# A change to a kernel

A Trainium2 kernel in raw Bass. Each change is traced through the code before it is run; then its result is given, and at the end why.

## The inputs

From the reference program:

~~~python
D_MODEL = 1024
BATCH = 1
SEQ = 256
DEPTH = 2
CHUNK = 64
N_MIXERS = 4
Q_BLOCK = 128
EPS = 1e-6
GMLP_CHUNK = 128
GMLP_WIDTH = 1024
GMLP_GROUPS = 8
GMLP_GROUP_DIM = GMLP_WIDTH // GMLP_GROUPS
DIFF_HEADS = 8
DIFF_HEAD_DIM = 64
DIFF_V_DIM = 2 * DIFF_HEAD_DIM
FOX_HEADS = 16
FOX_HEAD_DIM = 64
RNN_WIDTH = 1280
RNN_BLOCKS = 16
RNN_BLOCK_DIM = RNN_WIDTH // RNN_BLOCKS
RNN_CONV = 4
RGLRU_C = 8.0
D_FF = 2816
FFN_CONV = 3
REL_BUCKETS = 32
REL_MAX_DIST = 128
N_A = (DEPTH - 0 + N_MIXERS - 1) // N_MIXERS
N_B = (DEPTH - 1 + N_MIXERS - 1) // N_MIXERS
N_C = (DEPTH - 2 + N_MIXERS - 1) // N_MIXERS
N_D = (DEPTH - 3 + N_MIXERS - 1) // N_MIXERS
N_A_2 = DEPTH // 2
N_B_2 = DEPTH - N_A_2
POOL_WINDOWS = (2, 4, 8, 16)
POOL_GROUPS = len(POOL_WINDOWS)
GC = D_MODEL // POOL_GROUPS
N_HEADS = 16
HEAD_DIM = D_MODEL // N_HEADS
D_FF_2 = 4 * D_MODEL
_drawn_inputs = setup_inputs
def setup_inputs(seed=0):
    out = dict(first_inputs(seed))
    for name, value in second_inputs(seed + 1).items():
        if name != "x":
            out[name + "_2"] = value
    return out
def setup_inputs(seed=0):
    import zlib
    import numpy as np
    out = dict(_drawn_inputs(seed))
    spreads = {}
    factors = {'ffn_conv_b': 4.173, 'kv_norm_g_2': 2.983}
    for name, (base, spread) in spreads.items():
        noise = np.random.default_rng([zlib.crc32(name.encode()), seed]).standard_normal(out[name].shape)
        drawn = base * np.exp(spread * noise) if base else spread * noise
        out[name] = __import__('jax').numpy.asarray(drawn.astype(out[name].dtype))
    for name, factor in factors.items():
        out[name] = (out[name] * factor).astype(out[name].dtype)
    return out
~~~

## The kernel

This version passes the check below. Parts that the changes do not touch are left out, as marked.

~~~python
import math
from contextlib import ExitStack
import numpy as np
import concourse.bass as bass
from concourse import mybir
F32 = mybir.dt.float32
F32R = mybir.dt.float32r
ALU = mybir.AluOpType
ACT = mybir.ActivationFunctionType
AX = mybir.AxisListType
P = 128
T = 256
D = 1024
DT = D // P
NB = 4
# ... lines 16 to 18 left out
FI = FT // 2
F2 = 4096
MI = F2 // P // 2
UNIT = 16 * P
RAW = 3
CUT = 3
LAG = 2
TURN = 6
HD = 64
QK_SCALE = HD ** -0.5
LAMBDA_INIT = 0.8 - 0.6 * math.exp(-0.3)
WINDOWS = (2, 4, 8, 16)
PAD = 16
# ... lines 32 to 34 left out
KEYS = 3 * P
U_GMLP = 0
U_FFN0 = U_GMLP + 12
U_DIFF = U_FFN0 + 3 * FI
U_FFN1 = U_DIFF + 16
U_POOL = U_FFN1 + 3 * FI
U_MLP0 = U_POOL + 1
U_STICK = U_MLP0 + 2 * MI
U_MLP1 = U_STICK + 16
UNITS = U_MLP1 + 2 * MI
J_START, J_GMLP, J_FFN0, J_DIFF, J_FFN1, J_POOL, J_MLP0, J_STICK, J_MLP1 = range(-1, 8)
COLS = {}
# ... lines 47 to 50 left out
    COLS[_name] = _at
    _at += _n
NCOL = _at
# ... lines 54 to 57 left out
def norm_col(layer, n):
    return COLS["norm_g"] + (4 * layer + n) * DT
def build(nc, xT, cols, rows, ws, wsT, rel_bias, onehot, line_dram, lines_dram, out):
    ctx = ExitStack()
    with ctx:
        def sb(name, shape, dt=F32):
            return ctx.enter_context(nc.sbuf_tensor(name, shape, dt))
        def sem(name):
            return ctx.enter_context(nc.semaphore(name))
# ... lines 67 to 70 left out
        a_hi = sb("a_hi", [P, DT, T], F32R)
        a_lo = sb("a_lo", [P, DT, T], F32R)
        b_hi = sb("b_hi", [P, DT, T], F32R)
        b_lo = sb("b_lo", [P, DT, T], F32R)
        o_hi_t = sb("o_hi_t", [P, DT, T], F32R)
        o_lo_t = sb("o_lo_t", [P, DT, T], F32R)
        sq = sb("sq", [P, NB, 2 * T])
        sd1 = sb("sd1", [P, T])
        rs1 = sb("rs1", [P, T])
        sd2 = sb("sd2", [P, T + 2])
        rs2 = sb("rs2", [P, T + 2])
        prm = sb("prm", [P, NCOL])
        pool_g = sb("pool_g", [P, DT])
        mean1 = sb("mean1", [P, P])
        ones = sb("ones", [P, P])
        ident = sb("ident", [P, P])
        tri = sb("tri", [P, P])
        tmask = sb("tmask", [P, KEYS])
        bias = sb("bias", [P, 8, KEYS])
# ... lines 90 to 93 left out
        eps = sb("eps", [P, 1])
# ... lines 95 to 103 left out
        def view(at, *shape):
            n = math.prod(shape)
            assert at + n <= 42 * 256
            v = region[:, at:at + n]
            if len(shape) == 2:
                return v.rearrange("p (a b) -> p a b", a=shape[0])
            if len(shape) == 3:
                return v.rearrange("p (a b c) -> p a b c", a=shape[0], b=shape[1])
            return v
# ... lines 113 to 133 left out
        sp = view(6144 + 4 * KEYS, 2, 2, KEYS)
        eb = view(6144 + 8 * KEYS, 2, KEYS)
        ab = view(6144 + 10 * KEYS, 2, KEYS)
        HW = T + 2
        hb = region[:, 0:4 * 2 * HW].rearrange("p (s q t) -> p s q t", s=4, q=2)
        cv = view(2176, 4, 2, T)
        gl = view(4224, 4, T)
# ... lines 141 to 151 stand in the diff
        hi_ready, lo_ready, unit_done = sem("hi_ready"), sem("lo_ready"), sem("unit_done")
        x_landed = [sem(f"x_landed{b}") for b in range(NB)]
        prm_landed = sem("prm_landed")
        row_landed = sem("row_landed")
        rel_landed = sem("rel_landed")
        consts_set = sem("consts_set")
        eps_set = sem("eps_set")
# ... lines 159 to 165 stand in the diff
        mean2_done, sd2_ready, rs2_ready = sem("mean2_done"), sem("sd2_ready"), sem("rs2_ready")
        out_stored = sem("out_stored")
        v_gelu, u_scaled, u_gelu = sem("v_gelu"), sem("u_scaled"), sem("u_gelu")
        ln_step, ln_sd_ready, spatial_done = sem("ln_step"), sem("ln_sd_ready"), sem("spatial_done")
        gate_step, gate_hi, gate_lo = sem("gate_step"), sem("gate_hi"), sem("gate_lo")
        wst_masked = sem("wst_masked")
        line_made, line_copied, line_stored, bias_landed = (
            sem("line_made"), sem("line_copied"), sem("line_stored"), sem("bias_landed"))
        lines_stored = sem("lines_stored")
        bias_masked = sem("bias_masked")
        lam_step, lam_exp = sem("lam_step"), sem("lam_exp")
        dq_ready, dk_ready, dv_ready = sem("dq_ready"), sem("dk_ready"), sem("dv_ready")
        scores_done, scores_biased, max_ready, nmax_ready = (
            sem("scores_done"), sem("scores_biased"), sem("max_ready"), sem("nmax_ready"))
        exp_ready, rden_step, first_map, attn_ready = (
            sem("exp_ready"), sem("rden_step"), sem("first_map"), sem("attn_ready"))
        attn_turned, attnT_ready, av_done = sem("attn_turned"), sem("attnT_ready"), sem("av_done")
        half_set, o_squared, o_mean, o_rms, o_normed, o_turned, o_hi, o_lo, sub_ready = (
            sem("half_set"), sem("o_squared"), sem("o_mean"), sem("o_rms"), sem("o_normed"), sem("o_turned"),
            sem("o_hi"), sem("o_lo"), sem("sub_ready"))
        sq_ready, sk_ready, sv_ready = sem("sq_ready"), sem("sk_ready"), sem("sv_ready")
        z_done, z_masked, z_abs, z_exp, z_log, sp_ready = (
# ... lines 188 to 195 stand in the diff
                ("relu", "square", "hid_hi", "hid_lo")} for l in range(2)]
        def plus(c, k, it):
            return c if it is None else it * k + c
        def landed(eng, u, it=None):
            eng.wait_ge(raw_landed[u % RAW], plus(16 * (u // RAW + 1), 16 * (TURN // RAW), it))
        def split_hi(act, u, it=None):
# ... lines 202 to 204 left out
            if u >= CUT:
                act.wait_ge(unit_done, plus(u - CUT + 1, TURN, it))
            act.activation(w_hi[:, u % CUT, :], raw[:, u % RAW, :], ACT.Copy).then_inc(hi_ready, 1)
        def split_lo(dve, u, it=None):
# ... lines 209 to 211 left out
            dve.tensor_tensor(w_lo[:, u % CUT, :], raw[:, u % RAW, :], w_hi[:, u % CUT, :].bitcast(F32),
                              ALU.subtract).then_inc(lo_ready, 1)
# ... lines 214 to 217 left out
            return base + (2 * i - 2 if i >= LAG else i), base + (2 * i + 3 if i < MI - LAG else MI + i)
        GAINS = {
            J_START: (None, [norm_col(0, 0)]),
# ... lines 221 to 229 stand in the diff
        LAST = {J_GMLP: U_FFN0 - 1, J_FFN0: U_DIFF - 1, J_DIFF: U_FFN1 - 1, J_FFN1: U_POOL - 1,
                J_POOL: U_POOL, J_MLP0: U_STICK - 1, J_STICK: U_MLP1 - 1, J_MLP1: UNITS - 1}
        def early_splits(n):
            last = LAST[n]
            return (last + CUT, last + CUT + 1) if n in (J_GMLP, J_DIFF, J_POOL, J_STICK) else (last + CUT,)
        ahi_before = {n: 8 * sum(bool(GAINS[m][1]) for m in range(J_START, n)) for n in GAINS}
        def post_gain(n, j):
            return pool_g[:, j:j + 1] if n == J_POOL else prm[:, GAINS[n][0] + j:GAINS[n][0] + j + 1]
        acc_t = acc[:, :, :].rearrange("p b (e t) -> p (b e) t", e=2)
# ... lines 239 to 244 stand in the diff
            return wk[:, 3, 0:T] if t < DT - 2 else acc[:, t - (DT - 2), 0:T]
        def two(ap):
            return ap.rearrange("p (e t) -> p e t", e=2)
        block = ctx.enter_context(nc.Block())
        @block.sync
        def _(sp_):
            sp_.dma_start(prm[:, :], cols).then_inc(prm_landed, 16)
            for b in range(NB):
                sp_.dma_start(x[:, 2 * b:2 * b + 2, :], xT[:, 2 * b:2 * b + 2, :]).then_inc(x_landed[b], 16)
            for u in range(RAW):
                sp_.dma_start(raw[:, u, :], ws[u]).then_inc(raw_landed[u], 16)
            sp_.dma_start(relb[:, :], rel_bias).then_inc(rel_landed, 16)
            sp_.dma_start(hot[:, :], onehot).then_inc(rel_landed, 16)
            sp_.dma_start(row, rows.broadcast_to([P, NROW])).then_inc(row_landed, 16)
            sp_.dma_start(wst, wsT).then_inc(row_landed, 16)
            turns, rest = divmod(UNITS - RAW, TURN)
            with sp_.Fori(0, turns) as it:
                for c in range(TURN):
                    u = RAW + c
                    sp_.wait_ge(lo_ready, it * TURN + (u - RAW + 1))
                    sp_.dma_start(raw[:, u % RAW, :], ws[it * TURN + u]).then_inc(raw_landed[u % RAW], 16)
            for u in range(UNITS - rest, UNITS):
# ... lines 267 to 273 stand in the diff
        def _(pool):
            pool.memset(mean1[:, :], 1.0 / D).then_inc(consts_set, 1)
            pool.memset(ones[:, :], 1.0).then_inc(consts_set, 1)
            pool.memset(ident[:, :], 0.0).then_inc(consts_set, 1)
# ... lines 278 to 280 left out
            pool.affine_select(out=ident[:, :], in_=ident[:, :], compare_op=ALU.not_equal, fill=1.0, base=0,
                               pattern=[[-1, P]], channel_multiplier=1).then_inc(consts_set, 1)
            pool.affine_select(out=tri[:, :], in_=tri[:, :], compare_op=ALU.is_ge, fill=0.0, base=0,
                               pattern=[[-1, P]], channel_multiplier=1).then_inc(consts_set, 1)
            for c in (0, 2 * P):
                pool.affine_select(out=tmask[:, c:c + P], in_=tmask[:, c:c + P], compare_op=ALU.is_gt, fill=NEG,
                                   base=0, pattern=[[1, P]], channel_multiplier=-1).then_inc(consts_set, 1)
# ... lines 288 to 294 left out
            for at, off, n in ((0, P - 1, 2 * P), (2 * P, 2 * P - 1, P)):
                src = bass.AP(tensor=lines_dram.tensor, offset=off, ap=[[8 * REL - 1, P], [REL, 8], [1, n]])
                pool.dma_start(bias[:, :, at:at + n], src).then_inc(bias_landed, 16)
# ... lines 298 to 303 stand in the diff
                pool.wait_ge(o_squared, 4 * (j + 1))
# ... lines 305 to 310 stand in the diff
                pe.matmul(o, w, h, start=first, stop=False, skip_group_check=True)
                pe.matmul(o, w, l, start=False, stop=False, skip_group_check=True)
                return pe.matmul(o, wl, h, start=False, stop=last, skip_group_check=True)
            def unit_feat(u, bank, hi=a_hi, lo=a_lo, it=None, x_at=None, x_sem=alo_ready):
                pe.wait_ge(lo_ready, plus(u + 1, TURN, it))
                wh = w_hi[:, u % CUT, :].rearrange("p (k m) -> p k m", k=DT)
                wl = w_lo[:, u % CUT, :].rearrange("p (k m) -> p k m", k=DT)
                for k in range(DT):
                    if x_at is not None:
                        pe.wait_ge(x_sem, x_at + k + 1)
                    for m in range(2):
                        c = slice(m * P, (m + 1) * P)
# ... lines 323 to 329 stand in the diff
                for k in range(DT):
                    if x_at is not None:
# ... lines 332 to 338 stand in the diff
                pe.wait_ge(lo_ready, plus(u + 1, TURN, it))
                wh = w_hi[:, u % CUT, :].rearrange("p (k m) -> p k m", k=2)
                wl = w_lo[:, u % CUT, :].rearrange("p (k m) -> p k m", k=2)
                for m in range(DT):
                    for kk in range(2):
                        c = slice(m * P, (m + 1) * P)
                        mm = three(res[:, m // 2, (m % 2) * T:(m % 2 + 1) * T], wh[:, kk, c], wl[:, kk, c],
                                   k_hi(kk), k_lo(kk), first and kk == 0 and m % 2 == 0, False)
                mm.then_inc(unit_done, 1)
            def bank_mean(n, b, mean):
                pe.wait_ge(acc_squared, NB * n + b + 1)
                for e in range(2):
                    mm = pe.matmul(mean, mean1[:, :], sq[:, b, e * T:(e + 1) * T],
                                   start=b == 0 and e == 0, stop=b == NB - 1 and e == 1, skip_group_check=True)
                if b == NB - 1:
                    mm.then_inc(mean_done, 1)
            def last_down(n, u, k_hi, k_lo, res=acc, mean=wk[:, 3, 0:T]):
                pe.wait_ge(lo_ready, u + 1)
                wh = w_hi[:, u % CUT, :].rearrange("p (k m) -> p k m", k=2)
                wl = w_lo[:, u % CUT, :].rearrange("p (k m) -> p k m", k=2)
                for b in range(NB):
                    for m in (2 * b, 2 * b + 1):
                        c = slice(m * P, (m + 1) * P)
                        for kk in range(2):
                            mm = three(res[:, b, (m % 2) * T:(m % 2 + 1) * T], wh[:, kk, c], wl[:, kk, c],
                                       k_hi(kk), k_lo(kk), False, kk == 1)
                    mm.then_inc(unit_done if b == NB - 1 else bank_done, 1)
                    if b:
                        bank_mean(n, b - 1, mean)
                bank_mean(n, NB - 1, mean)
            def x_mean(n):
# ... lines 370 to 382 stand in the diff
                pe.wait_ge(rel_landed, 32)
                pe.matmul(wk[0:8, 3, 0:REL], relb[:, :], hot[:, :], start=True, stop=True).then_inc(line_made, 1)
            for q in range(4):
# ... lines 386 to 388 left out
                unit_token(u, q % 3, x_at=0 if q == 0 else None)
# ... lines 390 to 402 left out
            for g in range(8):
                if g % 2 == 0:
                    pe.wait_ge(u_scaled, 4)
                for n in range(2):
                    c = (g % 2) * T + n * P
                    mm = pe.matmul(wk[:, g // 2, c:c + P], gv[:, n, g * P:(g + 1) * P], wst[:, g, :],
                                   start=True, stop=True, skip_group_check=True)
                if g % 2:
                    mm.then_inc(spatial_done, 1)
# ... lines 412 to 417 left out
            last_down(J_GMLP, U_GMLP + 11, *b_pair(3))
            def ffn_up(l, base, i, it=None, x_at=None, mean_of=None):
                s = ffn[l]
                ua, ub, _ = ffn_units(base, i)
                if i >= 2:
# ... lines 423 to 429 stand in the diff
                s = ffn[l]
                pe.wait_ge(s["hid_lo"], plus(i + 1, 2, it))
# ... lines 432 to 437 stand in the diff
                with pe.Fori(0, (FI - 3) // 2) as it:
                    for i in (3, 4):
# ... lines 440 to 445 left out
            def diff_scores(h):
# ... lines 447 to 449 left out
                for m in range(2):
# ... lines 451 to 453 left out
                    mm = pe.matmul(acc[:, 2 * e + m, 2 * P:3 * P], qT[r, h, 0:P], kT[r, h, 0:P],
                                   start=True, stop=True, skip_group_check=True)
                mm.then_inc(scores_done, 1)
            def diff_turn(h):
                e = h % 2
                pe.wait_ge(attn_ready, 2 * (h + 1))
                for b, c in enumerate((2, 0, 1)):
                    mm = pe.transpose(acc[:, 2 * e, b * P:(b + 1) * P], pr[:, e, c * P:(c + 1) * P], ident[:, :])
                mm.then_inc(attn_turned, 1)
            def diff_av(h):
# ... lines 464 to 468 left out
                pe.matmul(acc[:, 2 * e + 1, P:T], prT[:, e, P:2 * P], av[:, 0, v],
                          start=True, stop=False, skip_group_check=True)
                pe.matmul(acc[:, 2 * e + 1, P:T], prT[:, e, 2 * P:3 * P], av[:, 1, v],
                          start=False, stop=True, skip_group_check=True).then_inc(av_done, 1)
            def diff_back(j):
                for h in (2 * j, 2 * j + 1):
                    e = h % 2
                    pe.wait_ge(o_normed, 2 * (h + 1))
# ... lines 477 to 493 stand in the diff
                pe.wait_ge(dq_ready, j + 1)
                pe.wait_ge(dk_ready, j + 1)
                diff_scores(2 * j)
# ... lines 497 to 509 stand in the diff
                for part in (diff_turn, diff_av):
                    part(2 * j)
# ... lines 512 to 514 left out
            for q in range(2):
                unit_down(U_DIFF + 12 + q, *b_pair(q), q == 0, res=wk)
            diff_back(3)
            pe.wait_ge(o_lo, 6)
            unit_down(U_DIFF + 14, *b_pair(2), False, res=wk)
# ... lines 520 to 537 stand in the diff
            def mlp_up(l, base, i, it=None, x_at=None):
                s = mlp[l]
                if i >= 3:
                    pe.wait_ge(s["relu"], plus(i - 2, 3, it))
                unit_feat(mlp_units(base, i)[0], i % 3, it=it, x_at=x_at)
# ... lines 543 to 561 left out
            def stick_z(t):
                if t:
                    pe.wait_ge(z_masked, t)
                for e in range(2):
# ... lines 566 to 568 left out
                    mm = pe.matmul(acc[:, e, 2 * P:3 * P], kT[r, t, P:2 * P], qT[r, t, P:2 * P],
                                   start=True, stop=True, skip_group_check=True)
                mm.then_inc(z_done, 1)
            def stick_cum(t):
# ... lines 573 to 575 left out
                for e in range(2):
# ... lines 577 to 580 left out
                    mm = pe.matmul(acc[:, 2 + e, 2 * P:3 * P], tri[:, :], sp[:, t % 2, e, 2 * P:3 * P],
                                   start=False, stop=True, skip_group_check=True)
                mm.then_inc(cum_done, 1)
            def stick_av(t):
# ... lines 585 to 587 left out
                for e in range(2):
# ... lines 589 to 592 left out
                    mm = pe.matmul(o[:, P:T], av[:, 1, h * HD:(h + 1) * HD], ab[:, e, 2 * P:3 * P],
                                   start=False, stop=True, skip_group_check=True)
                mm.then_inc(so_done, 1)
# ... lines 596 to 599 left out
                    stick_cum(t - 1)
                if t >= 2:
                    stick_av(t - 2)
# ... lines 603 to 609 stand in the diff
                        pe.wait_ge(sq_ready, t // 2 + 1)
                        pe.wait_ge(sk_ready, t // 2 + 1)
                    if t >= 2:
                        pe.wait_ge(sv_ready, 2 * ((t - 2) // 2 + 1))
                    stick_step(t)
            def o_pair(q):
                return lambda kk: o_hi_t[:, 2 * q + kk, :], lambda kk: o_lo_t[:, 2 * q + kk, :]
# ... lines 617 to 627 left out
        def _(act):
            def hi_of(dst, src, done, **kw):
                act.activation(dst, src, ACT.Copy, **kw).then_inc(done, 1)
            def junction(n):
                last = LAST.get(n)
                if n == J_START:
                    act.wait_ge(prm_landed, 16)
# ... lines 635 to 641 stand in the diff
                        if n == J_POOL:
                            for j in (2 * b, 2 * b + 1):
                                c = COLS["pool_scale"] + j
                                sqi = act.activation(sq_t[:, j, :], acc_t[:, j, :], ACT.Square, scale=prm[:, c:c + 1])
                        else:
                            sqi = act.activation(sq[:, b, :], result(n)[:, b, :], ACT.Square)
                        sqi.then_inc(acc_squared, 1)
                    act.wait_ge(mean_done, n + 1)
                    mean = {J_DIFF: acc[:, 0, 0:T], J_STICK: acc[:, 2, 0:T]}.get(n, wk[:, 3, 0:T])
                    act.activation(sd1[:, :], mean, ACT.Sqrt, bias=eps[:, 0:1]).then_inc(sd1_ready, 1)
                if n == J_MLP1:
                    return
                for g, dst, done in zip(GAINS[n][1], (a_hi, b_hi), (ahi_ready, bhi_ready)):
                    for j in range(DT):
# ... lines 656 to 673 stand in the diff
                    act.activation(dst[:, n, q * T:(q + 1) * T], wk[:, bank, n * T:(n + 1) * T], func,
                                   scale=rs2[:, T + n:T + n + 1]).then_inc(done, 1)
            act.wait_ge(eps_set, 1)
            junction(J_START)
            act.wait_ge(rs2_ready, 1)
# ... lines 679 to 681 left out
            for q in range(4):
# ... lines 683 to 686 left out
                if q == 0:
                    act.wait_ge(ln_step, 6)
                    act.activation(ln_sd, mv[:, :, 1], ACT.Sqrt, bias=eps[:, 0:1]).then_inc(ln_sd_ready, 1)
# ... lines 690 to 751 left out
            for j in range(4):
# ... lines 753 to 760 left out
                else:
                    act.wait_ge(rs2_ready, J_FFN0 + 2)
# ... lines 763 to 773 left out
            split_hi(act, U_DIFF + 12 + CUT)
            diff_o_hi(3)
            for q in (1, 2):
                split_hi(act, U_DIFF + 12 + q + CUT)
# ... lines 778 to 786 stand in the diff
                p = i % 3
                if i:
                    split_hi(act, mlp_units(base, i)[0] + CUT, it)
                act.wait_ge(s["relu"], plus(i + 1, 3, it))
                act.activation(rq[:, p, :], rl[:, p, :], ACT.Square).then_inc(s["square"], 1)
                if i >= 3:
                    act.wait_ge(unit_done, plus(mlp_units(base, i - 3)[1] + 1, TURN, it))
                act.activation(b_hi[:, 2 * p:2 * p + 2, :], two(rl[:, p, :]), ACT.Square).then_inc(s["hid_hi"], 1)
# ... lines 795 to 808 left out
            def stick_step(t):
                if t < DT:
# ... lines 811 to 813 left out
                    act.activation(eb, eb, ACT.Exp, scale=-1.0).then_inc(z_exp, 1)
                    act.wait_ge(z_exp, t + 1)
                    act.activation(eb, eb, ACT.Ln, bias=1.0).then_inc(z_log, 1)
# ... lines 817 to 824 left out
            for c in range(12):
                j, kind = divmod(c, 3)
                u = U_STICK + c
                split_hi(act, u + CUT)
                if kind == 2:
                    if j == 0:
                        act.wait_ge(rs2_ready, J_MLP0 + 2)
# ... lines 832 to 837 left out
            for q in (1, 2):
                split_hi(act, U_STICK + 12 + q + CUT)
            junction(J_STICK)
            mlp_phase(1, U_MLP1)
            junction(J_MLP1)
        @block.vector
        def _(dve):
            def junction(n):
# ... lines 846 to 860 stand in the diff
                    dve.scalar_tensor_tensor(out=lo[:, j, :], in0=x[:, j, :], scalar=prm[:, pre[k] + j:pre[k] + j + 1],
                                             in1=hi[:, j, :].bitcast(F32), op0=ALU.mult, op1=ALU.subtract)\
                       .then_inc(done, 1)
                if posts:
                    dve.wait_ge(sd1_ready, n + 1)
# ... lines 866 to 878 stand in the diff
                else:
                    dve.wait_ge(prm_landed, 16)
                    for j in range(DT):
                        dve.wait_ge(x_landed[j // 2], 16)
                        low(0, j)
                if n == J_MLP1:
                    return
                if n == J_START:
# ... lines 887 to 889 left out
                    dve.tensor_copy(line[:, :], wk[0:8, 3, 0:REL]).then_inc(line_copied, 1)
# ... lines 891 to 893 left out
                dve.wait_ge(x_squared, NB * (n + 1) + NB)
                dve.tensor_tensor(sq[:, 0, :], sq[:, 0, :], sq[:, 1, :], ALU.add).then_inc(x_partial, 1)
                dve.tensor_tensor(sq[:, 2, :], sq[:, 2, :], sq[:, 3, :], ALU.add).then_inc(x_partial, 1)
                dve.wait_ge(x_partial, 2 * (n + 1) + 2)
                dve.tensor_tensor(sq[:, 0, :], sq[:, 0, :], sq[:, 2, :], ALU.add).then_inc(x_summed, 1)
                if posts:
# ... lines 900 to 906 stand in the diff
                dve.tensor_tensor(dst, two(wk[:, bank, :]), rs2_two, ALU.mult).then_inc(done, 1)
            dve.memset(eps[:, :], EPS).then_inc(eps_set, 1)
            junction(J_START)
# ... lines 910 to 912 left out
            dve.tensor_tensor(lam_t[:, :, :], lam_row[:, :, 0, :], lam_row[:, :, 1, :], ALU.mult).then_inc(lam_step, 1)
            dve.wait_ge(lam_step, 1)
            dve.tensor_reduce(lam_s[:, :], lam_t[:, :, :], AX.X, ALU.add).then_inc(lam_step, 1)
            cs, cp = COLS["pool_scale"], COLS["mix_post"]
            dve.tensor_tensor(pool_g[:, :], prm[:, cs:cs + DT], prm[:, cp:cp + DT], ALU.mult).then_inc(pg_ready, 1)
            dve.tensor_scalar(sub_gain[:, :], prm[:, COLS["sub_g"]:COLS["sub_g"] + 1], 1.0 - LAMBDA_INIT, None,
                              ALU.mult).then_inc(sub_ready, 1)
# ... lines 920 to 928 left out
            def norm_v():
                dve.wait_ge(ln_sd_ready, 1)
                dve.reciprocal(ln_rs, ln_sd).then_inc(ln_step, 1)
                dve.wait_ge(ln_step, 7)
                for n in range(2):
                    dve.tensor_scalar(gv[:, n, :], gv[:, n, :], mv[:, n, 0:1], ln_rs[:, n:n + 1],
                                      ALU.subtract, ALU.mult).then_inc(ln_step, 1)
# ... lines 936 to 1072 left out
            split_lo(dve, U_DIFF + 12 + CUT)
            diff_o_lo(3)
            for q in (1, 2):
                split_lo(dve, U_DIFF + 12 + q + CUT)
# ... lines 1077 to 1113 stand in the diff
                s = mlp[l]
                u = mlp_units(base, i)[0]
                p = i % 3
                dve.wait_ge(unit_done, plus(u + 1, TURN, it))
                dve.scalar_tensor_tensor(out=two(rl[:, p, :]), in0=two(wk[:, p, :]), scalar=0.0, in1=rs2_two,
                                         op0=ALU.max, op1=ALU.mult).then_inc(s["relu"], 1)
# ... lines 1120 to 1123 left out
                dve.tensor_tensor(b_lo[:, 2 * p:2 * p + 2, :], two(rq[:, p, :]), b_hi[:, 2 * p:2 * p + 2, :].bitcast(F32),
                                  ALU.subtract).then_inc(s["hid_lo"], 1)
# ... lines 1126 to 1163 left out
            for c in range(12):
                j, kind = divmod(c, 3)
# ... lines 1166 to 1203 left out
def kernel(**inputs):
# ... lines 1205 to 1225 left out
    edge = np.stack([w / np.minimum(np.arange(PAD) + 1, w) for w in WINDOWS]).astype(np.float32).reshape(1, -1)
# ... lines 1227 to 1251 left out
~~~

## The check

Each version is built for the chip and then run in the instruction-level simulator with its race detector on. The run must end, and the outputs must be finite and agree with the reference within bounds. A version can fail by a data race, a semaphore race, a deadlock, NaN or inf, wrong values, a read of memory that it has not written, or a refusal by the build. The simulator fills memory that was never written with NaN and refuses most reads of bytes that still belong to an earlier tile. The race detector takes semaphore waits and drains, with what follows from them, as order. Queue order serves between TensorE's matmuls and transposes, except in the row-tile case below; on another engine it does not order a compute instruction's write after an earlier compute instruction's read, whatever the distance. It also counts as data races, when nothing orders them, two engines on one PSUM bank and 32-partition quadrant, reads included; two matmuls from different row tiles of one tiling mode into one bank and quadrant; and two Pool instructions in which different Q7 cores both read or both write the same 16 partitions, the cores being counted from each operand's start partition. A wait on an engine's compute instruction covers its earlier compute instructions. Most reads of SBUF or PSUM bytes last written under another tensor's name are refused, padding included.

## Change 1, to the kernel above

~~~diff
--- before.py
+++ after.py
@@ -141,11 +141,9 @@
         hf = view(5248, 4, T)
         rl = view(0, 3, 2 * T)
         rq = view(1536, 3, 2 * T)
-        PW = PAD + T
-        hp = view(0, DT, PW)
-        s_a = view(DT * PW, 2, PW)
-        s_b = view((DT + 2) * PW, 2, PW)
-        py = view((DT + 4) * PW, DT, T)
+        pz = view(4096, 2, D)
+        band = view(6400, len(WINDOWS), KEYS)
+        assert (5248 + 4 * T) <= 6400
         acc = ctx.enter_context(nc.psum_tensor("acc", [P, NB, 2 * T], F32))
         wk = ctx.enter_context(nc.psum_tensor("wk", [P, NB, 2 * T], F32))
         raw_landed = [sem(f"raw_landed{s}") for s in range(RAW)]
@@ -159,7 +157,8 @@
         bank_done = sem("bank_done")
         acc_squared, mean_done, sd1_ready, rs1_ready = (
             sem("acc_squared"), sem("mean_done"), sem("sd1_ready"), sem("rs1_ready"))
-        term_ready, x_ready = sem("term_ready"), sem("x_ready")
+        term_ready = sem("term_ready")
+        x_first, x_rest = sem("x_first"), sem("x_rest")
         ahi_ready, alo_ready = sem("ahi_ready"), sem("alo_ready")
         bhi_ready, blo_ready = sem("bhi_ready"), sem("blo_ready")
         x_squared, x_partial, x_summed = sem("x_squared"), sem("x_partial"), sem("x_summed")
@@ -188,8 +187,9 @@
             sem("z_done"), sem("z_masked"), sem("z_abs"), sem("z_exp"), sem("z_log"), sem("sp_ready"))
         cum_done, logw_ready, w_ready, so_done, so_hi, so_lo = (
             sem("cum_done"), sem("logw_ready"), sem("w_ready"), sem("so_done"), sem("so_hi"), sem("so_lo"))
-        pg_ready, pool_step, y_ready, y_hi, y_lo = (
-            sem("pg_ready"), sem("pool_step"), sem("y_ready"), sem("y_hi"), sem("y_lo"))
+        pg_ready, band_step, band_ready, pool_mapped, pool_done = (
+            sem("pg_ready"), sem("band_step"), sem("band_ready"), sem("pool_mapped"), sem("pool_done"))
+        pz_early, pz_late = sem("pz_early"), sem("pz_late")
         ffn = [{n: sem(f"ffn{l}_{n}") for n in
                 ("pad_zero", "padded", "tap2", "taps", "gelu", "gated", "hid_hi", "hid_lo")} for l in range(2)]
         mlp = [{n: sem(f"mlp{l}_{n}") for n in
@@ -221,9 +221,9 @@
             J_GMLP: (norm_col(0, 1), [norm_col(0, 2)]),
             J_FFN0: (norm_col(0, 3), [norm_col(1, 0)]),
             J_DIFF: (norm_col(1, 1), [norm_col(1, 2)]),
-            J_FFN1: (norm_col(1, 3), []),
+            J_FFN1: (norm_col(1, 3), [COLS["mix_pre"]]),
             J_POOL: (None, [COLS["mlp_pre"]]),
-            J_MLP0: (COLS["mlp_post"], [COLS["kv_norm"], COLS["mix_pre"] + DT]),
+            J_MLP0: (COLS["mlp_post"], [COLS["mix_pre"] + DT, COLS["kv_norm"]]),
             J_STICK: (COLS["mix_post"] + DT, [COLS["mlp_pre"] + DT]),
             J_MLP1: (COLS["mlp_post"] + DT, []),
         }
@@ -239,6 +239,16 @@
         sq_t = sq[:, :, :].rearrange("p b (e t) -> p (b e) t", e=2)
         x_b = x[:, :, :].rearrange("p (b e) t -> p b (e t)", e=2)
         rs2_two = rs2[:, 0:T].unsqueeze(1).broadcast_to([P, 2, T])
+        def x_tile_ready(eng, n, j):
+            if j < 2:
+                eng.wait_ge(x_first, 2 * n + j + 1)
+            else:
+                eng.wait_ge(x_rest, (DT - 2) * n + j - 1)
+        def group_mapped(eng, g):
+            if g == NB - 1:
+                eng.wait_ge(unit_done, U_POOL + 1)
+            else:
+                eng.wait_ge(pool_mapped, g + 1)
         def result(n):
             return wk if n in (J_DIFF, J_STICK) else acc
         def stick_out(t):
@@ -267,7 +277,7 @@
                 sp_.wait_ge(lo_ready, u - RAW + 1)
                 sp_.dma_start(raw[:, u % RAW, :], ws[u]).then_inc(raw_landed[u % RAW], 16)
             for b in range(NB):
-                sp_.wait_ge(x_ready, NB * J_MLP1 + b + 1)
+                x_tile_ready(sp_, J_MLP1, 2 * b + 1)
                 sp_.dma_start(out[:, 2 * b:2 * b + 2, :], x[:, 2 * b:2 * b + 2, :]).then_inc(out_stored, 16)
             sp_.wait_ge(out_stored, 16 * NB)
         @block.gpsimd
@@ -298,6 +308,12 @@
             pool.wait_ge(bias_landed, 32)
             pool.memset(bias[0:64, :, P + 64:2 * P], NEG).then_inc(bias_masked, 1)
             pool.memset(bias[0:64, :, 2 * P + 64:3 * P], NEG).then_inc(bias_masked, 1)
+            def junction(n):
+                for j in range(2, DT):
+                    pool.wait_ge(term_ready, DT * n + j + 1)
+                    pool.tensor_tensor(x[:, j, :], x[:, j, :], sq_t[:, j, :], ALU.add).then_inc(x_rest, 1)
+            junction(J_GMLP)
+            junction(J_FFN0)
             pool.wait_ge(half_set, 1)
             for j in range(4):
                 c = slice(4 * j, 4 * j + 4)
@@ -305,6 +321,36 @@
                 pool.tensor_scalar(o_ms[:, c], o_ss[:, c], 1.0 / P, EPS, ALU.mult, ALU.add).then_inc(o_mean, 1)
                 pool.wait_ge(o_mean, j + 1)
                 pool.tensor_tensor(o_rs[:, c], o_ms[:, c], minus_half[:, :], ALU.pow).then_inc(o_rms, 1)
+            junction(J_DIFF)
+            steps = 0
+            for g, w in enumerate(WINDOWS):
+                pool.memset(band[:, g, :], 1.0 / w).then_inc(band_step, 1)
+            steps += len(WINDOWS)
+            for keep in range(2):
+                pool.wait_ge(band_step, steps)
+                for g, w in enumerate(WINDOWS):
+                    for at, n in ((0, T), (T, P)):
+                        b = band[:, g, at:at + n]
+                        if keep == 0:
+                            ins = pool.affine_select(out=b, in_=b, compare_op=ALU.is_ge, fill=0.0, base=0,
+                                                     pattern=[[1, n]], channel_multiplier=-1)
+                        else:
+                            ins = pool.affine_select(out=b, in_=b, compare_op=ALU.is_ge, fill=0.0, base=w - 1,
+                                                     pattern=[[-1, n]], channel_multiplier=1)
+                        ins.then_inc(band_step, 1)
+                steps += 2 * len(WINDOWS)
+            pool.wait_ge(band_step, steps)
+            for g in range(len(WINDOWS)):
+                edge = prm[:, COLS["pool_edge"] + g * PAD:COLS["pool_edge"] + (g + 1) * PAD]
+                pool.tensor_tensor(band[:, g, 0:PAD], band[:, g, 0:PAD], edge, ALU.mult).then_inc(band_step, 1)
+            steps += len(WINDOWS)
+            pool.wait_ge(band_step, steps)
+            for g in range(len(WINDOWS)):
+                for at in (0, T):
+                    b = band[:, g, at:at + P]
+                    pool.tensor_tensor(b, b, ident[:, :], ALU.subtract).then_inc(band_ready, 1)
+            for n in (J_FFN1, J_POOL, J_MLP0, J_STICK, J_MLP1):
+                junction(n)
         @block.tensor
         def _(pe):
             def three(o, w, wl, h, l, first, last):
@@ -323,7 +369,7 @@
                         mm = three(wk[:, bank, m * T:(m + 1) * T], wh[:, k, c], wl[:, k, c],
                                    hi[:, k, :], lo[:, k, :], k == 0 and m == 0, k == DT - 1)
                 mm.then_inc(unit_done, 1)
-            def unit_token(u, bank, x_at=None):
+            def unit_token(u, bank, x_at=None, hi=a_hi, lo=a_lo):
                 pe.wait_ge(lo_ready, u + 1)
                 wh = w_hi[:, u % CUT, :].rearrange("p (k m) -> p k m", k=DT)
                 wl = w_lo[:, u % CUT, :].rearrange("p (k m) -> p k m", k=DT)
@@ -332,7 +378,7 @@
                         pe.wait_ge(alo_ready, x_at + k + 1)
                     for n in range(2):
                         c = slice(n * P, (n + 1) * P)
-                        mm = three(wk[:, bank, n * T:(n + 1) * T], a_hi[:, k, c], a_lo[:, k, c],
+                        mm = three(wk[:, bank, n * T:(n + 1) * T], hi[:, k, c], lo[:, k, c],
                                    wh[:, k, :], wl[:, k, :], k == 0 and n == 0, k == DT - 1)
                 mm.then_inc(unit_done, 1)
             def unit_down(u, k_hi, k_lo, first, it=None, res=acc):
@@ -370,13 +416,14 @@
                 if n == J_START:
                     pe.wait_ge(line_copied, 1)
                 pe.wait_ge(x_summed, n + 2)
-                for e in range(2):
+                for e in range(2 if n != J_FFN1 else 0):
                     pe.matmul(wk[:, 3, 0:T], mean1[:, :], sq[:, 0, e * T:(e + 1) * T],
                               start=e == 0, stop=e == 1, skip_group_check=True)
                 for tt in range(2):
                     for e in range(2):
                         mm = pe.matmul(wk[:, 3, T + tt:T + tt + 1], sq[:, 0, e * T + tt * P:e * T + (tt + 1) * P],
-                                       mean1[:, 0:1], start=False, stop=e == 1, skip_group_check=True)
+                                       mean1[:, 0:1], start=n == J_FFN1 and tt == 0 and e == 0, stop=e == 1,
+                                       skip_group_check=True)
                 mm.then_inc(mean2_done, 1)
             pe.wait_ge(consts_set, 9)
             def line_by_position():
@@ -423,7 +470,6 @@
                     pe.wait_ge(s["padded"], plus(2 * (i - 2) + 2, 4, it))
                 unit_feat(ua, 2 * (i % 2), it=it, x_at=x_at)
                 if mean_of is not None:
-                    x_mean(mean_of)
                     pe.wait_ge(sd2_ready, mean_of + 2)
                 unit_feat(ub, 2 * (i % 2) + 1, it=it)
             def ffn_down(l, base, i, it=None):
@@ -432,6 +478,7 @@
                 unit_down(ffn_units(base, i)[2], *b_pair(i % 2), i == 0, it=it)
             def ffn_phase(l, base, n):
                 ffn_up(l, base, 0, x_at=ahi_before[n])
+                x_mean(n)
                 ffn_up(l, base, 1, mean_of=n)
                 ffn_up(l, base, 2)
                 ffn_down(l, base, 0)
@@ -477,17 +524,17 @@
                     for n in range(2):
                         mm = pe.transpose(acc[:, 2 * e, n * P:(n + 1) * P], on[:, e, n * P:(n + 1) * P], ident[:, :])
                     mm.then_inc(o_turned, 1)
-            def projections(base, j, kind, n, q_hi, q_lo, q_sem, released):
+            def projections(base, j, kind, n, released, kv_hi=a_hi, kv_lo=a_lo, kv_sem=alo_ready):
                 if j:
                     pe.wait_ge(released[kind], j * (2 if kind == 2 else 1))
                 u = base + 3 * j + kind
                 if kind == 0:
-                    unit_feat(u, 0, q_hi, q_lo, x_at=(0 if q_sem is blo_ready else ahi_before[n]) if j == 0 else None,
-                              x_sem=q_sem)
+                    unit_feat(u, 0, x_at=ahi_before[n] if j == 0 else None)
                 elif kind == 1:
-                    unit_feat(u, 1, x_at=ahi_before[n] if j == 0 else None)
+                    kv_at = 0 if kv_sem is blo_ready else ahi_before[n]
+                    unit_feat(u, 1, kv_hi, kv_lo, x_at=kv_at if j == 0 else None, x_sem=kv_sem)
                 else:
-                    unit_token(u, 2)
+                    unit_token(u, 2, hi=kv_hi, lo=kv_lo)
                     if j == 0:
                         x_mean(n)
             def scores_pair(j):
@@ -497,13 +544,13 @@
                 diff_scores(2 * j + 1)
             dreleased = (dq_ready, dk_ready, dv_ready)
             for j in range(4):
-                projections(U_DIFF, j, 0, J_FFN0, a_hi, a_lo, alo_ready, dreleased)
+                projections(U_DIFF, j, 0, J_FFN0, dreleased)
                 if j:
                     diff_back(j - 1)
-                projections(U_DIFF, j, 1, J_FFN0, a_hi, a_lo, alo_ready, dreleased)
+                projections(U_DIFF, j, 1, J_FFN0, dreleased)
                 if j:
                     scores_pair(j)
-                projections(U_DIFF, j, 2, J_FFN0, a_hi, a_lo, alo_ready, dreleased)
+                projections(U_DIFF, j, 2, J_FFN0, dreleased)
                 if j == 0:
                     scores_pair(j)
                 pe.wait_ge(dv_ready, 2 * (j + 1))
@@ -520,18 +567,29 @@
             pe.wait_ge(o_lo, 8)
             last_down(J_DIFF, U_DIFF + 15, *b_pair(3), res=wk, mean=acc[:, 0, 0:T])
             ffn_phase(1, U_FFN1, J_DIFF)
-            x_mean(J_FFN1)
             pe.wait_ge(lo_ready, U_POOL + 1)
             wh = w_hi[:, U_POOL % CUT, :].rearrange("p (g k m) -> p g k m", g=4, k=2)
             wl = w_lo[:, U_POOL % CUT, :].rearrange("p (g k m) -> p g k m", g=4, k=2)
             for g in range(4):
-                pe.wait_ge(y_lo, g + 1)
+                for kk in range(2):
+                    pe.wait_ge(alo_ready, ahi_before[J_FFN1] + 2 * g + kk + 1)
+                    for n in range(2):
+                        c = slice(n * P, (n + 1) * P)
+                        mm = three(acc[:, g, n * T:(n + 1) * T], a_hi[:, 2 * g + kk, c], a_lo[:, 2 * g + kk, c],
+                                   wh[:, g, kk, :], wl[:, g, kk, :], kk == 0 and n == 0, kk == 1)
+                mm.then_inc(unit_done if g == NB - 1 else pool_mapped, 1)
+            x_mean(J_FFN1)
+            pe.wait_ge(band_ready, 2 * len(WINDOWS))
+            for g in range(4):
+                pe.wait_ge(pz_early, g + 1)
+                pe.wait_ge(pz_late, g + 1)
                 for m in range(2):
-                    for kk in range(2):
-                        c = slice(m * P, (m + 1) * P)
-                        mm = three(acc_t[:, 2 * g + m, :], wh[:, g, kk, c], wl[:, g, kk, c],
-                                   b_hi[:, 2 * g + kk, :], b_lo[:, 2 * g + kk, :], m == 0 and kk == 0, kk == 1)
-                mm.then_inc(unit_done if g == NB - 1 else bank_done, 1)
+                    f = slice((2 * g + m) * P, (2 * g + m + 1) * P)
+                    pe.matmul(acc[:, g, m * T:(m + 1) * T], pz[:, 0, f], band[:, g, 0:T],
+                              start=True, stop=False, skip_group_check=True)
+                    mm = pe.matmul(acc[:, g, m * T + P:(m + 1) * T], pz[:, 1, f], band[:, g, T:T + P],
+                                   start=False, stop=True, skip_group_check=True)
+                mm.then_inc(pool_done if g == NB - 1 else bank_done, 1)
                 if g:
                     bank_mean(J_POOL, g - 1, wk[:, 3, 0:T])
             bank_mean(J_POOL, NB - 1, wk[:, 3, 0:T])
@@ -603,7 +661,7 @@
             sreleased = (sq_ready, sk_ready, sv_ready)
             for c in range(12):
                 j, kind = divmod(c, 3)
-                projections(U_STICK, j, kind, J_MLP0, b_hi, b_lo, blo_ready, sreleased)
+                projections(U_STICK, j, kind, J_MLP0, sreleased, b_hi, b_lo, blo_ready)
                 t = STICK_AT.get(c)
                 if t is not None:
                     if t % 2 == 0 and t < DT:
@@ -635,7 +693,9 @@
                 else:
                     act.activation(table[:, :], eps[:, :], ACT.Sqrt)
                     for b in range(NB):
-                        if b == NB - 1:
+                        if b == NB - 1 and n == J_POOL:
+                            act.wait_ge(pool_done, 1)
+                        elif b == NB - 1:
                             act.wait_ge(unit_done, last + 1)
                         else:
                             act.wait_ge(bank_done, (NB - 1) * n + b + 1)
@@ -656,18 +716,19 @@
                         if n == J_START:
                             act.wait_ge(x_landed[j // 2], 16)
                         elif dst is a_hi:
-                            act.wait_ge(x_ready, NB * n + j // 2 + 1)
+                            x_tile_ready(act, n, j)
                         hi_of(dst[:, j, :], x[:, j, :], done, scale=prm[:, g + j:g + j + 1])
                 if n == J_START:
                     split_hi(act, 0)
                 for b in range(NB):
                     if n > J_START:
-                        act.wait_ge(x_ready, NB * n + b + 1)
+                        x_tile_ready(act, n, 2 * b + 1)
                     act.activation(sq[:, b, :], x_b[:, b, :], ACT.Square).then_inc(x_squared, 1)
                 for u in (1, 2) if n == J_START else early_splits(n):
                     split_hi(act, u)
                 act.wait_ge(mean2_done, n + 2)
-                act.activation(sd2[:, :], wk[:, 3, 0:T + 2], ACT.Sqrt, bias=eps[:, 0:1]).then_inc(sd2_ready, 1)
+                c = slice(T if n == J_FFN1 else 0, T + 2)
+                act.activation(sd2[:, c], wk[:, 3, c], ACT.Sqrt, bias=eps[:, 0:1]).then_inc(sd2_ready, 1)
             def token_copy(u, q, bank, dst, func, done):
                 act.wait_ge(unit_done, u + 1)
                 for n in range(2):
@@ -778,9 +839,11 @@
             junction(J_DIFF)
             ffn_phase(1, U_FFN1)
             junction(J_FFN1)
+            act.wait_ge(rs2_ready, J_FFN1 + 2)
             for g in range(4):
-                act.wait_ge(y_ready, g + 1)
-                hi_of(b_hi[:, 2 * g:2 * g + 2, :], py[:, 2 * g:2 * g + 2, :], y_hi)
+                group_mapped(act, g)
+                act.activation(pz[:, 0, g * T:(g + 1) * T], acc[:, g, 0:T], ACT.Copy, scale=rs2[:, T:T + 1])\
+                   .then_inc(pz_early, 1)
             junction(J_POOL)
             def mlp_step(l, base, i, it=None):
                 s = mlp[l]
@@ -846,15 +909,13 @@
                 last = LAST.get(n)
                 posts = n > J_START
                 pre = GAINS[n][1]
-                def term(b):
-                    for j in (2 * b, 2 * b + 1):
-                        ins = dve.scalar_tensor_tensor(out=sq_t[:, j, :], in0=two(result(n)[:, b, :])[:, j % 2, :],
-                                                       scalar=post_gain(n, j),
-                                                       in1=rs1[:, :], op0=ALU.mult, op1=ALU.mult)
-                    ins.then_inc(term_ready, 1)
-                def add(b):
-                    dve.wait_ge(term_ready, NB * n + b + 1)
-                    dve.tensor_tensor(x_b[:, b, :], x_b[:, b, :], sq[:, b, :], ALU.add).then_inc(x_ready, 1)
+                def term(j):
+                    dve.scalar_tensor_tensor(out=sq_t[:, j, :], in0=two(result(n)[:, j // 2, :])[:, j % 2, :],
+                                             scalar=post_gain(n, j), in1=rs1[:, :], op0=ALU.mult, op1=ALU.mult)\
+                       .then_inc(term_ready, 1)
+                def add(j):
+                    dve.wait_ge(term_ready, DT * n + j + 1)
+                    dve.tensor_tensor(x[:, j, :], x[:, j, :], sq_t[:, j, :], ALU.add).then_inc(x_first, 1)
                 def low(k, j):
                     hi, lo, got, done = ((a_hi, a_lo, ahi_ready, alo_ready), (b_hi, b_lo, bhi_ready, blo_ready))[k]
                     dve.wait_ge(got, (ahi_before[n] if k == 0 else 0) + j + 1)
@@ -866,13 +927,13 @@
                     dve.reciprocal(rs1[:, :], sd1[:, :]).then_inc(rs1_ready, 1)
                     dve.wait_ge(rs1_ready, n + 1)
                     term(0)
-                    for b in range(NB):
-                        if b + 1 < NB:
-                            term(b + 1)
-                        add(b)
-                        if b and pre:
-                            low(0, 2 * b - 2)
-                            low(0, 2 * b - 1)
+                    term(1)
+                    add(0)
+                    add(1)
+                    for j in range(2, DT):
+                        term(j)
+                        if pre:
+                            low(0, j - 2)
                     if pre:
                         low(0, DT - 2)
                         low(0, DT - 1)
@@ -900,7 +961,8 @@
                     for u in early_splits(n):
                         split_lo(dve, u)
                 dve.wait_ge(sd2_ready, n + 2)
-                dve.reciprocal(rs2[:, :], sd2[:, :]).then_inc(rs2_ready, 1)
+                c = slice(T if n == J_FFN1 else 0, T + 2)
+                dve.reciprocal(rs2[:, c], sd2[:, c]).then_inc(rs2_ready, 1)
                 dve.wait_ge(rs2_ready, n + 2)
             def feat_copy(u, bank, dst, done):
                 dve.wait_ge(unit_done, u + 1)
@@ -1077,37 +1139,10 @@
             junction(J_DIFF)
             ffn_phase(1, U_FFN1)
             junction(J_FFN1)
-            steps = 0
-            def pooled(ins):
-                nonlocal steps
-                ins.then_inc(pool_step, 1)
-                steps += 1
-            pooled(dve.memset(hp[:, :, 0:PAD], 0.0))
-            for j in range(DT):
-                c = COLS["mix_pre"] + j
-                pooled(dve.scalar_tensor_tensor(out=hp[:, j, PAD:PW], in0=x[:, j, :], scalar=prm[:, c:c + 1],
-                                                in1=rs2[:, 0:T], op0=ALU.mult, op1=ALU.mult))
-            for g, w in enumerate(WINDOWS):
-                cur = hp[:, 2 * g:2 * g + 2, :]
-                k = 1
-                while k < w:
-                    nxt = s_a if k in (1, 4) else s_b
-                    f = 2 * k - 1
-                    dve.wait_ge(pool_step, steps)
-                    pooled(dve.tensor_tensor(nxt[:, :, f:PW], cur[:, :, f:PW], cur[:, :, f - k:PW - k], ALU.add))
-                    cur = nxt
-                    k *= 2
-                edge = prm[:, COLS["pool_edge"] + g * PAD:COLS["pool_edge"] + (g + 1) * PAD]
-                edge = edge.unsqueeze(1).broadcast_to([P, 2, PAD])
-                dve.wait_ge(pool_step, steps)
-                pooled(dve.tensor_tensor(cur[:, :, PAD:2 * PAD], cur[:, :, PAD:2 * PAD], edge, ALU.mult))
-                dve.wait_ge(pool_step, steps)
-                dve.scalar_tensor_tensor(out=py[:, 2 * g:2 * g + 2, :], in0=cur[:, :, PAD:PW], scalar=1.0 / w,
-                                         in1=hp[:, 2 * g:2 * g + 2, PAD:PW], op0=ALU.mult, op1=ALU.subtract)\
-                   .then_inc(y_ready, 1)
-                dve.wait_ge(y_hi, g + 1)
-                dve.tensor_tensor(b_lo[:, 2 * g:2 * g + 2, :], py[:, 2 * g:2 * g + 2, :],
-                                  b_hi[:, 2 * g:2 * g + 2, :].bitcast(F32), ALU.subtract).then_inc(y_lo, 1)
+            for g in range(4):
+                group_mapped(dve, g)
+                dve.tensor_scalar(pz[:, 1, g * T:(g + 1) * T], acc[:, g, T:2 * T], rs2[:, T + 1:T + 2], None,
+                                  ALU.mult).then_inc(pz_late, 1)
             dve.wait_ge(pg_ready, 1)
             junction(J_POOL)
             def mlp_step(l, base, i, it=None):
~~~

### Trace

1. Hunks in order.
- Views: `hp`, `s_a`, `s_b`, `py` go; `pz` (`region` 4096..6143) and `band` (6400..7935) come.
- `x_ready` splits into `x_first` and `x_rest`; new `band_step`, `band_ready`, `pool_mapped`, `pool_done`, `pz_early`, `pz_late`.
- `GAINS`: `J_FFN1` gains `mix_pre`; the two gains of `J_MLP0` swap.
- Helpers `x_tile_ready`, `group_mapped`; the output store uses the first.
- Pool: a `junction` adding `sq_t` into `x` tiles 2..7; the build of `band`.
- `unit_token` and `projections`: q from `a`, k and v from the `kv_*` pair.
- `x_mean`: at `J_FFN1` only columns T, T+1 of `wk` bank 3; the call moves from `ffn_up` into `ffn_phase`.
- PE pool phase: token-major map into `acc[:, g]`, then band matmuls into the same banks.
- ACT: `pool_done` wait, new x waits, sliced `sd2`, copy of `acc[:, g, 0:T]` to `pz[:, 0]`.
- DVE: per-tile `term` and `add`, sliced `rs2`, pooling block replaced by a scale of `acc[:, g, T:2 * T]` into `pz[:, 1]`.

2. Junction counts, with J_GMLP = 0, J_FFN1 = 3, J_POOL = 4, J_MLP1 = 7. `term_ready` rises 8 per junction, and both adders wait `DT * n + j + 1`: n = 0, j = 2 needs 3; n = 7, j = 7 needs 64, the final total. `x_first` rises 2 per junction: n = 3, j = 1 needs 8. `x_rest` rises 6: n = 0, j = 2 needs 1; n = 7, j = 7 needs 42 + 6 = 48, again the total. Each semaphore has a single incrementing engine.

3. Is an `x` or `sq` tile touched before its adder finishes? `x_tile_ready(act, n, 2 * b + 1)` waits on the add of the later tile of bank b, which covers the earlier one on that engine, so the Square into `sq[:, b, :]` follows both reads of `sq_t`. DVE `low(0, j - 2)` waits `ahi_ready`, which ACT raises after `x_tile_ready(act, n, j)`; the Pool write is thereby ordered before the DVE read. All Pool operands start at partition 0, so every Q7 core keeps its own 16. A cycle between ACT and DVE does not form, since `term(j)` is issued before any `low` that depends on tile j.

4. Does the Pool queue block? `junction(J_GMLP)` stands behind `pool.wait_ge(bias_landed, 32)`, which depends on `line_copied`, raised at `J_START`. The lines between are left out. The `o_squared` loop follows `junction(J_FFN0)` and precedes `junction(J_DIFF)`, matching program order.

5. `band`: 6400 + 4 × 384 = 7936, inside 42 × 256 = 10752. Its memsets follow the Pool wait `term_ready` ≥ 24, after the differential attention finished, and FFN views end at 5248 + 1024 = 6272. `band_step` waits are 4, 12, 20, 24, matching 4 + 8 + 8 + 4 increments; `band_ready` reaches 8. Values: entry (p, c) is 1/w for 0 ≤ c − p ≤ w − 1, minus identity on columns 0..127 and T..T+127, a causal window mean minus self. The last PE read precedes `pool_done`, far ahead of the `sp` writes at 7680 onward.

6. `ahi_before`: `J_FFN1` now counts, so `ahi_before[3]` = 32 and `ahi_before[4]` = 40; producers raise 8 at that junction through `if pre`. PE waits 33 for g = 0, kk = 0 and 40 for g = 3, kk = 1. Consistent.

7. `x_mean` move. In `ffn_phase` it now follows `ffn_up(…, 0)`, which writes `wk` banks 0 and 1, and `pe.wait_ge(sd2_ready, mean_of + 2)` still guards the bank 3 write of `ub` at i = 1. At `J_FFN1` the first matmul has `start=True` on column T; column T + 1 finds its bit clear and overwrites. ACT and DVE take only `slice(T, T + 2)`, the columns written. `rs2[:, 0:T]` is rewritten at `J_POOL` before the MLP reads it.

8. Gain swap: `a` now holds `mix_pre + DT` and feeds q; `b` holds `kv_norm` and feeds k with `x_at = 0` on `blo_ready`. The v unit runs after k, whose waits reached `blo_ready` 8. The operand routing agrees with the swap.

9. The new readers of `acc`. Shape `[P, NB, 2 * T]` fp32 gives 512 values, 2 KiB, per index g: one bank each. ACT runs `act.wait_ge(rs2_ready, J_FFN1 + 2)`, then per g `group_mapped(act, g)` and reads `acc[:, g, 0:T]`. DVE leaves `junction(J_FFN1)` through `dve.wait_ge(rs2_ready, n + 2)`, the same value 5, then per g `group_mapped(dve, g)` and reads `acc[:, g, T:2 * T]`. Both operands cover all 128 partitions of bank g.

10. Does anything order the two reads of bank g? For g = 0 each engine waits `rs2_ready` ≥ 5 and `pool_mapped` ≥ 1. All four groups were mapped before `x_mean(J_FFN1)`, from which `rs2_ready` = 5 follows, so every `group_mapped` wait is already met. ACT never waits `pz_late`, DVE never waits `pz_early`; only PE waits on those. For g = 1, 2 the waits are `pool_mapped` 2, 3, and for g = 3 `unit_done` ≥ `U_POOL + 1`, again PE increments only. The DVE loop is printed whole, and the last ACT event it has observed is `sd2_ready`, which precedes the ACT copies. The last DVE event ACT has observed is `rs2_ready`, which precedes the DVE scales. The Trainium skill, page "PSUM — Partial Sum Buffer", states that two engines on one bank and quadrant collide, ScalarE read against VectorE read included, even on disjoint columns. The check counts this as a data race. The pair is unordered on all four banks, whatever the schedule.

11. Remaining PE pool lines. The band matmuls into bank g wait both `pz_early` and `pz_late` at g + 1, so the overwrite follows both reads. For m = 1, `start=True` clears the bits of the bank after the m = 0 group is complete, leaving its data. Columns P..T of each half accumulate the `pz[:, 1]` product, as needed. Operands are fp32 on both sides. `bank_done` still rises 3 at `J_POOL`, and `pool_done` replaces the `unit_done` wait for bank 3.

12. Removed block: its waits were `pool_step` and `y_hi` only, with `y_ready` and `y_lo` removed on ACT and PE alike. `pz` overlaps `gl` and `hf`, whose last readers precede `last_down` of the FFN and hence `rs2_ready` = 5.

13. Weighing. Counts, views and values in steps 2 to 8, 11 and 12 close on printed lines. The fault of step 10 rests wholly on printed lines and holds on every schedule: ACT and DVE read `acc` bank 0 after the same `rs2_ready` value with no semaphore between them. The run is expected to stop there with a PSUM bank conflict reported as a data race.

Verdict before the run: it fails with a data race (chance of passing: 4 in 100).

### Result

The version failed with a data race.

~~~text
PsumBankConflict: PSUM bank conflict (core 0): DVE READ(acc) and the earlier Activation READ(acc) both use PSUM bank 0, partitions 0-31, and nothing orders them: the earlier instruction is Activation instruction #409 and engine DVE is only synchronized with Activation instructions through #408.
Prior Instruction I-7052 : ACT Activation wait:S[pool_mapped]>=1 out=[dt.float32@region_set+4096:[[10752, 128], [1, 256]]] in=[dt.float32@acc_set:[[2048, 128], [1, 256]], 0, dt.float32@rs2_set+256:[[258, 128], [1, 1]], 0] func=ActivationFunctionType.Copy  update:S[pz_early]++1
Current Instruction I-8648 : DVE TensorScalarPtr wait:S[pool_mapped]>=1 out=[dt.float32@region_set+5120:[[10752, 128], [1, 256]]] in=[dt.float32@acc_set+256:[[2048, 128], [1, 256]], dt.float32@rs2_set+257:[[258, 128], [1, 1]]] op0=AluOpType.mult reverse0=False op1=AluOpType.bypass reverse1=False apply_transpose=False is_tensor_scalar_addr=False is_scalar_tensor_tensor=False is_tensor_tensor_scan=False negate_second_output=False  update:S[pz_late]++1
~~~

## Trying a fix

Step 10 found this fault. Activation #409 reads `acc` bank 0 on `pool_mapped` ≥ 1 and raises `pz_early`; DVE reads columns 256 onward on the same wait, synchronized only through #408. A repair can order DVE's read of bank g behind ACT's copy g; `pz_early` already counts those.

~~~diff
--- before.py
+++ after.py
@@ -1142,4 +1142,5 @@
             for g in range(4):
                 group_mapped(dve, g)
+                dve.wait_ge(pz_early, g + 1)
                 dve.tensor_scalar(pz[:, 1, g * T:(g + 1) * T], acc[:, g, T:2 * T], rs2[:, T + 1:T + 2], None,
                                   ALU.mult).then_inc(pz_late, 1)
~~~

DVE reads bank g only after ACT's copy of it has completed, while ACT's next copy is in another bank. ACT never waits on `pz_late`, so no cycle forms, and PE still waits on both counts before overwriting. `pz_early` reaches 4, the last value awaited. The junction reads of `acc` are separated by `sd1_ready`. The remaining risk is a fault later in the band phase or in left-out lines, which the first error could have hidden; it looks modest. Chance of passing: 87 in 100.

The patched version passed the check.

The run confirms that DVE's wait on `pz_early` at `g + 1` cures the fault for every bank; the patched version was not run on a chip. It gives up the overlap of the two reads of one bank; ACT may still copy a later bank while DVE scales bank g. The passing run shows no other fault behind the first. PE's own `pz_early` wait is now implied by `pz_late` and could go, which no run tested.

## Why change 1 failed

The deciding rule is the check's, repeated in the message: unordered accesses of two engines to one PSUM bank and quadrant race, reads included. The Trainium skill's PSUM page says that such readers mostly get wrong data, so a chip would likely be harmed too (not run). Before the change the pooling block read `x` and `hp` in SBUF. The junction's readers of `acc` were, and still are, separated by `mean_done` and `sd1_ready`.

The trace in hindsight. Step 10 decided it, with the bank size from step 9. Step 5 is false in one detail: it gives every kept `band` entry as 1/w, but the multiply by `edge` (`w / np.minimum(np.arange(PAD) + 1, w)`) makes the entries of columns c < w − 1 of the first block 1/(c + 1). Step 12 named `gl` and `hf` under `pz` but left out `cv`, whose range 2176..4223 overlaps 4096..4223. Step 4 (`bias_landed` depending on `line_copied`), step 5 (attention views under `band`) and step 12 (last FFN readers) rested on left-out lines. Step 13 is therefore false where it says that steps 2 to 8, 11 and 12 close on printed lines. The patched version keeps that code and passes, so the check finds no fault there. The trace named no second fault.

To carry over. When PSUM evacuation is shared between ACT and DVE, map each operand to its bank and quadrant. A split by columns within one bank and quadrant needs the two readers ordered, by a wait or by what follows from other waits, since a common wait on the producer does not order them.
